# A change to a kernel

A Trainium2 kernel in Tile. Each change is traced through the code before it is run; then its result is given, and at the end why.

## The inputs

From the reference program:

~~~python
D_MODEL = 1024
BATCH = 1
SEQ = 512
DEPTH = 2
GRID_W = 64
CTX_LEN = 256
RWKV_WIDTH = D_MODEL // 2
HEAD_DIM = 64
RWKV_HEADS = RWKV_WIDTH // HEAD_DIM
LORA_W = 64
LORA_A = 64
LORA_G = 128
DECAY_SCALE = 0.606531
GN_EPS = 6.4e-4
RWKV_COLS = 3 * RWKV_WIDTH + 2 * LORA_W + 2 * LORA_A + LORA_G
RWKV_SPLITS = (RWKV_WIDTH, 2 * RWKV_WIDTH, 3 * RWKV_WIDTH, 3 * RWKV_WIDTH + LORA_W, 3 * RWKV_WIDTH + 2 * LORA_W,
               3 * RWKV_WIDTH + 2 * LORA_W + LORA_A, 3 * RWKV_WIDTH + 2 * LORA_W + 2 * LORA_A)
HYENA_WIDTH = D_MODEL // 2
HYENA_COLS = 3 * HYENA_WIDTH
FILTER_BANDS = 16
FILTER_EMB = 1 + 2 * FILTER_BANDS
FILTER_HIDDEN = 64
HYENA_MIN_DECAY = math.log(1e-2) / 1.5
HYENA_MAX_DECAY = math.log(1e-2) / 0.3
GATE_COLS = 2 * D_MODEL
PROJ_COLS = RWKV_COLS + HYENA_COLS + GATE_COLS
N_EXPERTS = 16
N_GROUPS = 4
EXPERTS_PER_GROUP = N_EXPERTS // N_GROUPS
TOP_K = 2
D_EXPERT = D_MODEL
MOE_BLOCK = 128
ALPHA = (2 * DEPTH) ** 0.25
LN_EPS = 1e-5
~~~

The reference program's inputs, by name, type and shape:

~~~text
x: float32 [1, 512, 1024]
c: float32 [1, 1024]
ctx: float32 [1, 256, 1024]
c_ctx: float32 [1024]
w_mod: float32 [2, 1024, 6144]
b_mod: float32 [2, 6144]
w_in: float32 [2, 1024, 5504]
rwkv_mu: float32 [2, 1920]
rwkv_w0: float32 [2, 2, 512]
rwkv_w2: float32 [2, 2, 64, 512]
rwkv_a0: float32 [2, 2, 512]
rwkv_a2: float32 [2, 2, 64, 512]
rwkv_g2: float32 [2, 128, 512]
rwkv_k_k: float32 [2, 512]
rwkv_k_a: float32 [2, 512]
rwkv_r_k: float32 [2, 512]
rwkv_lnx_g: float32 [2, 512]
rwkv_lnx_b: float32 [2, 512]
hy_conv_w: float32 [2, 3, 1536]
hy_conv_b: float32 [2, 1536]
hy_f_w1: float32 [2, 33, 64]
hy_f_b1: float32 [2, 64]
hy_f_w2: float32 [2, 64, 64]
hy_f_b2: float32 [2, 64]
hy_f_w3: float32 [2, 64, 64]
hy_f_b3: float32 [2, 64]
hy_f_wout: float32 [2, 64, 512]
hy_freq: float32 [2, 64]
hy_bias: float32 [2, 512]
w_branch: float32 [2, 2, 512, 1024]
w_out: float32 [2, 1024, 1024]
ln_g: float32 [2, 2, 1024]
ln_b: float32 [2, 2, 1024]
w_router: float32 [1024, 16]
router_bias: float32 [16]
w_gate: float32 [2, 16, 1024, 1024]
w_up: float32 [2, 16, 1024, 1024]
w_down: float32 [2, 16, 1024, 1024]
~~~

## The kernel

This version passes the check below. Parts that the changes do not touch are left out, as marked.

~~~python
import math
from contextlib import ExitStack
import numpy as np
import concourse.bass as bass
from concourse import mybir
F32 = mybir.dt.float32
F32R = mybir.dt.float32r
I32 = mybir.dt.int32
AF = mybir.ActivationFunctionType
ALU = mybir.AluOpType
AX = mybir.AxisListType
PSUM = bass.MemoryType.PSUM
DRAM = bass.MemoryType.DRAM
DS = 0.606531
ALPHA = 4.0 ** 0.25
LN_EPS = 1e-5
GN_EPS = 6.4e-4
NTOK, NCTX, NLAT = 768, 256, 512
CAPS = ([256] + [192] * 4 + [128] * 8 + [64] * 3, [256] + [128] * 8 + [64] * 7)
TURN = ([(0, 15, 14), (1, 13), (2, 5), (3, 6), (4, 7), (8,), (9,), (10,), (11,), (12,)],
        [(0, 15, 14), (1,), (13,), (2,), (12,), (3,), (11,), (4,), (10,), (5,), (6,), (7,), (8,), (9,)])
COMB = (0, 2, 4), (2, 4)
ACT_BUFS = 5
GATES, NPI, NPM = (10, 6), (1, 1), (3, 3)
MODS = (0, 1, 2, 3), ()
RAWB, GSB = (3, 4), (2, 2)
# ... lines 27 to 42 left out
NOVF = (most_overflow(CAPS[0], 2 * NTOK, NTOK), most_overflow(CAPS[1], 2 * NLAT, NLAT))
NSB = tuple(sum(-(-c // 128) for c in caps) for caps in CAPS)
P_BMOD, P_MU, P_W0, P_A0, P_KK, P_KA, P_RK, P_CW, P_CB, P_HB, P_LG, P_LB = 0, 48, 63, 71, 79, 83, 87, 91, 127, 139, 143, 147
NPAR = 151
IO_BLK, IO_THR, IO_TOK, IO_UP, IO_CAP = 256, 320, 328, 336, 464
CON_COLS = (("ident", 128), ("maskR", 384), ("scan", 512), ("cols", 6), ("i16", 256), ("bones", 128), ("sel4", 2))
def perm_channels():
    out = []
    for jp in range(2):
        for hf in range(2):
            for m in range(2):
                h = 2 * (2 * jp + m) + (1 - hf)
                out += list(range(64 * h, 64 * h + 64))
    return np.array(out)
# ... lines 57 to 70 left out
def shape_constants():
    C = {}
# ... lines 73 to 88 left out
    C["sel4"] = np.tile(np.concatenate([np.eye(2), np.eye(2), np.zeros((28, 2))], 0), (4, 1))
# ... lines 90 to 123 left out
class Rwkv:
    def __init__(self, tc, nc, C, pools, emit_ctx=True):
        self.tc, self.nc, self.C = tc, nc, C
        self.pools = pools
        self.emit_ctx = emit_ctx
    RING = 2
    AHEAD = 1
    CD = 0
    def ring(self, pool, i):
        for d in range(2):
            self.PT[d, i] = pool.tile([128, 8, 65], F32, name=f"P{d}{i}", tag=f"P{d}{i}")
            self.TT[d, i] = pool.tile([128, 2, 4, 2, 192], F32, name=f"T{d}{i}", tag=f"T{d}{i}")
    def setup(self):
        pool = self.pools['st']
        for i in range(1, self.RING):
            self.ring(pool, i)
        self.W = pool.tile([128, 16, 32], F32, name="W", tag="W")
        self.Us = [pool.tile([128, 2, 2, 4, 192], F32, name=f"U{i}", tag=f"U{i}") for i in range(self.RING)]
        self.PB, self.SB = [[pool.tile([128, 4, 128], F32, name=f"{n}{d}", tag=f"{n}{d}") for d in range(2)] for n in ("PB", "SB")]
    def fill(self, d, i):
        nc, C = self.nc, self.C
        nc.gpsimd.memset(self.PT[d, i][:, :, 0 if d == 0 else 64], 1.0)
        t = self.TT[d, i]
        idn = lambda h: C['ident'][64*h:64*h+64, None, None, 64*h:64*h+64].to_broadcast([64, 2, 4, 64])
        nc.scalar.copy(t[0:64, :, :, 0, 0:64], idn(0))
        nc.scalar.copy(t[64:128, :, :, 1, 128:192], idn(1))
        if not self.emit_ctx:
            nc.gpsimd.memset(t[64:128, :, :, 0, 64:128], 0.0)
            nc.gpsimd.memset(t[0:64, :, :, 1, 64:128], 0.0)
    def zeros(self):
        ms = self.nc.gpsimd.memset
        for d in range(2):
            for t in (self.PB[d], self.SB[d]):
                ms(t[0:64, :, 64:128], 0.0)
                ms(t[64:128, :, 0:64], 0.0)
        ms(self.W[:, :, 16:32], 0.0)
        if not self.emit_ctx:
            for t in self.Us:
                ms(t[0:64, :, :, :, 64:128].rearrange("p d c j x -> p (d c j) x"), 0.0)
                ms(t[64:128, :, :, :, 0:64].rearrange("p d c j x -> p (d c j) x"), 0.0)
    def front(self, B, d, i):
# ... lines 165 to 170 left out
        rkk = w.tile([128, 3, 4, 128], F32, name="rkk", tag="rkk")
        nc.sync.dma_start(rkk, C['rkk'][pr])
        rT, kT, kkT = rkk[:, 0], rkk[:, 1], rkk[:, 2]
        tw = w.tile([128, 4, 128], F32, name="tw", tag="tw")
        ta = w.tile([128, 4, 128], F32, name="ta", tag="ta")
        for (dst, wt, src, b) in ((tw, C['w2'], C['lw'], C['w0h']), (ta, C['a2'], C['la'], C['a0h'])):
            ps = pl['psl'].tile([128, 4, 128], F32, name="psl", tag="psl")
# ... lines 178 to 188 left out
        P = self.PT[d, i % self.RING]
        o = 1 if d == 0 else 0
        nc.scalar.activation(P[:, :, o:o+64], cum, AF.Exp, scale=-DS/2)
        iP = w.tile([128, 4, 128], F32, name="iP", tag="iP")
# ... lines 193 to 195 left out
        def jct(ap):
            return ap.rearrange("p j (c t) -> p j c t", t=64)
        def od(ap):
            return ap if d == 0 else ap[:, :, :, ::-1]
        TT = self.TT[d, i % self.RING]
        T = [TT[:, c] for c in range(2)]
# ... lines 202 to 211 left out
        kkiP, kiP, g, an = w.tile([128, 4, 128], F32, name="kkiP", tag="kkiP"), iP, w.tile([128, 4, 128], F32, name="g", tag="g"), ta
# ... lines 213 to 223 left out
    def back(self, B, d, i):
        nc, C, pl = self.nc, self.C, self.pools
        emit = self.emit_ctx or B['pr'][d] >= 2
        U, T, K2 = B['U'], B['T'][d], B['K2'][d]
        kE, kO = (slice(0, 64), slice(64, 128)) if i < self.RING else (slice(0, 128), slice(0, 128))
        for c in range(2):
            for jp in range(2):
                pE = pl['psm'].tile([128, 2, 256], F32, name="pE", tag="psm")
                pO = pl['psm'].tile([128, 2, 256], F32, name="pO", tag="psm")
                for jj in range(2):
                    j = 2*jp + jj
                    lE = K2[kE, c, j, 0]; lO = K2[kO, c, j, 1]
                    if emit:
                        nc.tensor.matmul(pE[:, jj, 0:192], lE, T[c][kE, j, 0, :], start=True, stop=True)
                        nc.tensor.matmul(pO[:, jj, 0:192], lO, T[c][kO, j, 1, :], start=True, stop=True)
                    else:
                        v3 = lambda ap: ap.rearrange("p (b t) -> p b t", t=64)[:, ::2, :]
                        nc.tensor.matmul(v3(pE[:, jj, 0:192]), lE, v3(T[c][kE, j, 0, :]), start=True, stop=True)
                        nc.tensor.matmul(v3(pO[:, jj, 0:192]), lO, v3(T[c][kO, j, 1, :]), start=True, stop=True)
                js = slice(2*jp, 2*jp+2)
                M = C['maskR'][:, d]
                b4 = lambda ap: ap.rearrange("p j (b t) -> p j b t", t=64)
                pE4 = pE.rearrange("p j (b t) -> p j b t", t=64); pO4 = pO.rearrange("p j (b t) -> p j b t", t=64)
                Ud = U[:, d, c]
                T4 = T[c].rearrange("p j h (b t) -> p j h b t", t=64)
                nc.scalar.copy(Ud[0:64, js, 0:64], pE[0:64, :, 0:64])
                nc.scalar.copy(T[c][64:128, js, 0, 0:64], pE[64:128, :, 0:64])
                nc.scalar.copy(Ud[64:128, js, 64:128], pO[64:128, :, 128:192])
                nc.scalar.copy(T[c][0:64, js, 1, 128:192], pO[0:64, :, 128:192])
                if emit:
                    me = M[:, 1:3].rearrange("p b t -> p (b t)")[:, None, :]; mo = M[:, 0:2].rearrange("p b t -> p (b t)")[:, None, :]
                    nc.vector.tensor_tensor(Ud[0:64, js, 64:192], pE[0:64, :, 64:192], me[0:64].to_broadcast([64, 2, 128]), ALU.mult)
                    nc.vector.tensor_tensor(T[c][64:128, js, 0, 64:192], pE[64:128, :, 64:192], me[64:128].to_broadcast([64, 2, 128]), ALU.mult)
                    nc.vector.tensor_tensor(T[c][0:64, js, 1, 0:128], pO[0:64, :, 0:128], mo[0:64].to_broadcast([64, 2, 128]), ALU.mult)
                    m1 = M[:, None, 1, :]; m0 = M[:, None, 0, :]
                    nc.vector.tensor_tensor(Ud[64:128, js, 0:64], pO[64:128, :, 64:128], m1[64:128].to_broadcast([64, 2, 64]), ALU.mult)
                    nc.vector.tensor_tensor(Ud[64:128, js, 128:192], pO[64:128, :, 0:64], m0[64:128].to_broadcast([64, 2, 64]), ALU.mult)
                else:
                    m0 = M[:, None, 0, :]
                    lo, hi = slice(0, 64), slice(64, 128)
                    for (dst, src, ps_) in ((Ud[0:64, js, 128:192], pE[0:64, :, 128:192], lo), (T[c][64:128, js, 0, 128:192], pE[64:128, :, 128:192], hi),
                                            (T[c][0:64, js, 1, 0:64], pO[0:64, :, 0:64], lo), (Ud[64:128, js, 128:192], pO[64:128, :, 0:64], hi)):
                        nc.vector.tensor_tensor(dst, src, m0[ps_].to_broadcast([64, 2, 64]), ALU.mult)
    def inverse(self, B):
        nc, C, pl = self.nc, self.C, self.pools
        U = B['U']
# ... lines 270 to 273 left out
        def fv(flat, off, dims):
            return bass.AP(tensor=flat.tensor, offset=flat[:, off:].offset, ap=[list(flat.ap[0])] + [[s, n] for s, n in dims])
        flat = lambda t: t.rearrange("p a b -> p (a b)")
        D = ip.tile([128, 16, 16], F32, name="D", tag="D")
        for i in range(2):
            S = ip.tile([128, 16, 32], F32, name="S", tag="S", bufs=2)
# ... lines 280 to 288 left out
        X = ip.tile([128, 16, 16], F32, name="X", tag="X")
        Df, Xf = flat(D), flat(X)
        tt(Xf, Df, C['i16'], ALU.add)
        tmp = ip.tile([128, 512], F32, name="tmp", tag="tmp")
        Tv = ip.tile([128, 64], F32, name="Tv", tag="Tv")
# ... lines 294 to 313 left out
        XF = ip.tile([128, 16, 32], F32, name="XF", tag="S", bufs=2)
        for a in range(2):
            nc.scalar.activation(XF[:, :, 16 * a:16 * a + 16], X, AF.Copy, scale=cols[:, 4 + a:5 + a])
        Z = ip.tile([128, 16, 32], F32, name="Z", tag="Z")
        nc.vector.transpose(Z.rearrange("p h (a t) -> p t h a", a=2), XF)
        ZT = ip.tile([128, 16, 32], F32, name="ZT", tag="ZT")
        nc.vector.transpose(ZT, Z)
        W = self.W
        psm = pl['psi']
        half = lambda h: slice(64 * h, 64 * h + 64)
        def psi(n, name):
            t = [psm.tile([128, 16, n], F32, name=name, tag=f"psi{h}") for h in range(pl['npi'])]
            return [t[0], t[-1]]
# ... lines 327 to 342 left out
        ZT = ip.tile([128, 16, 32], F32, name="ZT", tag="ZT")
        nc.vector.transpose(ZT, Z)
        WT = ip.tile([128, 16, 32], F32, name="WT", tag="S", bufs=2)
# ... lines 346 to 363 left out
    def new(self, n):
        fp = n
        bp = (1 - n) if n < 2 else 5 - (n - 2)
        return dict(T={}, P={}, K2={}, pr=(fp, bp))
    def load_V(self, d, chunk, R):
        nc, C = self.nc, self.C
        V = C['Vr' if d else 'Vd'][chunk]
        nc.sync.dma_start(R[64:128, :, 0, :], V[64:128])
        nc.sync.dma_start(R[0:64, :, 1, :], V[0:64])
    def start(self):
        nc = self.nc
        self.R = {}
        for d, ch in ((0, 0), (1, 3)):
            R = self.pools['R'].tile([128, 4, 2, 64], F32, name=f"R{d}", tag=f"R{d}")
            nc.vector.memset(R[0:64, :, 0, :], 0.0)
            nc.vector.memset(R[64:128, :, 1, :], 0.0)
            self.load_V(d, ch, R)
            self.R[d] = R
        self.seen = set()
    def order(self, d):
        return list(range(12)) if d == 0 else [3, 2, 1, 0] + list(range(11, 3, -1))
    def chain(self, B, step, n):
        nc, C, pl = self.nc, self.C, self.pools
        for d in range(2):
# ... lines 388 to 392 left out
            R = self.R[d]; T = B['T'][d][c]; U = B['U'][:, d, c]; P = B['P'][d]
# ... lines 394 to 396 left out
            pA = pl['psC'].tile([128, 2, 4, 64], F32, name="pA", tag=f"cA{x}")
            pB = pl['psC'].tile([128, 4, 128], F32, name="pB", tag=f"cB{x}")
# ... lines 399 to 403 left out
            PB, SB = self.PB[d], self.SB[d]
            for h in range(2):
                nc.scalar.copy(PB[hs[h], :, hs[h]], pA[hs[h], 0])
            last = pos == 11
            for j in range(4):
                for h in range(2):
                    for q in range(2):
                        if emit or q == h:
                            mm(pB[hs[q], j, hs[h]], T[:, j, h, ct[h][1 + q]], R[:, j, h],
                               start=(j == 0 and (h == 0 or not emit)), stop=False, skip_group_check=True)
            for j in range(4):
                for h in range(2):
                    mm(pA[hs[h], 1, j], U[:, j, 128:192], PB[:, j, hs[h]], start=True, stop=True)
            for h in range(2):
                nc.scalar.copy(SB[hs[h], :, hs[h]], pA[hs[h], 1])
            for j in range(4):
                if emit:
                    mm(pB[:, j], U[:, j, 0:128], SB[:, j], start=False, stop=(j == 3), skip_group_check=True)
                else:
                    for h in range(2):
                        mm(pB[hs[h], j, hs[h]], U[:, j, hs[h]], SB[:, j, hs[h]], start=False, stop=(j == 3 and h == 1), skip_group_check=True)
            pE, pO = pB[:, :, lo], pB[:, :, hi]
            if not last:
                Rn = pl['R'].tile([128, 4, 2, 64], F32, name=f"R{d}", tag=f"R{d}")
                self.load_V(d, seq[pos+1], Rn)
                li = 64 if d == 0 else 0
                Pv = P.rearrange("p (j c) t -> p j c t", c=2)[:, :, c, li:li+1]
                nc.vector.tensor_tensor(Rn[0:64, :, 0, :], pE[0:64], Pv[0:64].to_broadcast([64, 4, 64]), ALU.mult)
                nc.vector.tensor_tensor(Rn[64:128, :, 1, :], pO[64:128], Pv[64:128].to_broadcast([64, 4, 64]), ALU.mult)
                self.R[d] = Rn
            if emit:
                Y = C['Y'][:, chunk if self.emit_ctx else chunk - 4]
                if chunk in self.seen:
                    nc.vector.tensor_tensor(Y[64:128], pE[64:128], Y[64:128], ALU.add)
                    nc.vector.tensor_tensor(Y[0:64], pO[0:64], Y[0:64], ALU.add)
                else:
                    nc.scalar.copy(Y[64:128], pE[64:128])
                    nc.scalar.copy(Y[0:64], pO[0:64])
                    self.seen.add(chunk)
    def early(self):
        pool, ms = self.pools['hi'], self.nc.gpsimd.memset
        self.PT, self.TT = {}, {}
        self.ring(pool, 0)
        self.K2 = [pool.tile([128, 2, 4, 2, 2, 64], F32, name=f"K2{i}", tag=f"K2{i}") for i in range(2)]
        self.nk2 = 0
        self.B = [self.new(n) for n in range(6)]
        for d in range(2):
            self.fill(d, 0)
            self.front(self.B[0], d, 0)
            t = self.K2[d]
            ms(t[64:128, :, :, 0].rearrange("p c j q x -> p (c j) (q x)"), 0.0)
            ms(t[0:64, :, :, 1].rearrange("p c j q x -> p (c j) (q x)"), 0.0)
    def run(self):
        self.setup()
        B = self.B
        for n in range(6):
            B[n]['U'] = self.Us[n % self.RING]
        self.start()
        for n in range(6):
            for d in range(2):
                if d == 0 and n:
                    self.front(B[n], 1, n)
                elif d == 1 and n < 5:
                    self.front(B[n + 1], 0, n + 1)
                if n == 0 and d == 0:
                    self.zeros()
                if n == 0:
                    for i in range(1, self.RING):
                        self.fill(d, i)
                self.back(B[n], d, n)
                if d == 0 and n:
                    self.chain2(B[n - 1], n - 1)
            self.inverse(B[n])
    def chain2(self, B, n):
        for step in range(2):
            self.chain(B, step, n)
def f32(ap):
    return ap.bitcast(F32)
class Kern:
    def __init__(self, tc, A, dbg=None):
        self.tc, self.nc, self.A = tc, tc.nc, A
        self.dbg = dbg or {}
        self.stop = self.dbg.get("stop")
    def hilo(self, hi, lo, src):
        self.nc.scalar.copy(hi, src)
        self.nc.vector.tensor_tensor(lo, src, f32(hi), ALU.subtract)
    def mm3(self, out, lh, ll, rh, rl, first, last):
        mm = self.nc.tensor.matmul
        mm(out, lh, rh, start=first, stop=False)
        mm(out, lh, rl, start=False, stop=False)
        mm(out, ll, rh, start=False, stop=last)
    def dump(self, name, ap):
        if name in self.A:
            self.nc.sync.dma_start(self.A[name], ap)
    def run(self):
        with ExitStack() as st:
            self.g = st.enter_context(self.tc.tile_pool(name="glob", bufs=1))
            self.dr = st.enter_context(self.tc.tile_pool(name="dr", bufs=1, space=DRAM))
            self.setup()
            for l in range(2):
                self.layer(l)
                if self.stop and self.stop[1] == l:
                    break
    def gt(self, shape, name, dtype=F32):
        return self.g.tile(shape, dtype, name=name, tag=name)
    def dt_(self, shape, name, dtype=F32):
        return self.dr.tile(shape, dtype, name=name, tag=name)
    def setup(self):
        nc, A = self.nc, self.A
        self.C = C = {}
        cc = self.gt([128, 8, 2], "cc")
        nc.sync.dma_start(cc, A["cc"])
        par = self.gt([128, 2, NPAR], "par")
        nc.scalar.dma_start(par, A["par"].rearrange("l p n -> p l n"))
        con = self.gt([128, A["con"].shape[1]], "con")
        nc.scalar.dma_start(con, A["con"])
        o = 0
        for k, n in CON_COLS:
            C[k] = con[:, o:o + n]
            o += n
        C["maskR4"] = C["maskR"].rearrange("p (d b t) -> p d b t", d=2, b=3)
        self.par, self.dpar = [], []
        for l in range(2):
            p = par[:, l]
            d = self.gt([128, 43], f"dpar{l}")
            ts = nc.vector.tensor_scalar
            ts(d[:, 0:15], p[:, P_MU:P_MU + 15], -1.0, 1.0, ALU.mult, ALU.add)
            ts(d[:, 15:31], p[:, P_W0:P_W0 + 16], 0.5, None, ALU.mult)
            ts(d[:, 31:35], p[:, P_KA:P_KA + 4], -0.5, 1.0, ALU.mult, ALU.add)
            ts(d[:, 35:39], p[:, P_KA:P_KA + 4], 0.5, None, ALU.mult)
            ts(d[:, 39:43], p[:, P_KA:P_KA + 4], -1.0, 2.0, ALU.mult, ALU.add)
            self.par.append(p)
            self.dpar.append(d)
        self.c32 = self.gt([128, 8, 32], "c32")
        nc.vector.memset(self.c32, 0.0)
        nc.scalar.activation(self.c32[:, :, 0:2], cc, AF.Silu)
        self.modT = [self.gt([128, 16, 2], f"modT{l}") for l in range(2)]
        self.modrow = [self.dt_([2, 6144], f"modrow{l}") for l in range(2)]
        self.rkk = self.dt_([6, 128, 3, 4, 128], "rkk")
        self.Vd = self.dt_([12, 128, 4, 64], "Vd")
        self.Vr = self.dt_([12, 128, 4, 64], "Vr")
        self.bvd = self.dt_([128, 4, NTOK], "bvd")
# ... lines 546 to 553 left out
    def layer(self, l):
# ... lines 555 to 557 left out
        with ExitStack() as st:
            self.mix_st, self.lora_st = st.enter_context(ExitStack()), st.enter_context(ExitStack())
            self.mix = self.mix_st.enter_context(tc.tile_pool(name="mix", bufs=1, side="right"))
            self.lora = self.lora_st.enter_context(tc.tile_pool(name="lora", bufs=1, side="right"))
            with ExitStack() as s2:
                self.project(l, s2)
            if self.stop == ("B", l):
                return
            with ExitStack() as s2:
                self.rwkv(l, s2)
            if self.stop == ("C", l):
                return
            with ExitStack() as s2:
                self.merge(l, s2, st)
            if self.stop == ("D", l):
                return
            with ExitStack() as s2:
                self.moe(l, s2)
    def zero_overflow(self, pool):
        nc = self.nc
        zero = pool.tile([128, 512], F32, name="zero", tag="zero")
# ... lines 579 to 588 left out
    def mod(self, l, n, wr, sm, acc_, small, kk, dma, tag="mraw"):
        nc, C, A = self.nc, self.C, self.A
        acc = acc_()
        for k0 in range(0, 8, kk):
            raw = wr.tile([128, kk, 512], F32, name="mraw", tag=tag)
# ... lines 594 to 597 left out
        row = sm.tile([128, 512], F32, name="mrow", tag="mrow")
# ... lines 599 to 609 left out
        else:
            nc.tensor.matmul(p[0:2], C["sel4"], row, start=True, stop=True)
            b2 = sm.tile([2, 512], F32, name="mb", tag="mb")
# ... lines 613 to 617 left out
    def project(self, l, st):
# ... lines 619 to 621 left out
        pool = lambda name, bufs, **kw: st.enter_context(tc.tile_pool(name=name, bufs=bufs, **kw))
# ... lines 623 to 626 left out
        xin = s_in.enter_context(tc.tile_pool(name="xin", bufs=2))
        ps = pool("bps", 2, space=PSUM)
        s_pq = ExitStack()
        pq = s_pq.enter_context(tc.tile_pool(name="bpq", bufs=2, space=PSUM))
        if l == 0:
            mr, ms = (s_in.enter_context(tc.tile_pool(name=n, bufs=b)) for n, b in (("mraw", 4), ("msm", 1)))
            for i, n in enumerate((0, 2, 1, 3)):
                self.mod(0, n, mr, ms, lambda: pq.tile([128, 512], F32, name="hz", tag="hz"),
                         lambda: pq.tile([128, 512], F32, name="pq", tag="pq"), 4, (nc.sync, nc.scalar)[i % 2])
        self.lw = self.lora.tile([128, NTOK], F32, name="lw", tag="lw")
        self.la = self.lora.tile([128, NTOK], F32, name="la", tag="la")
        self.w2 = self.lora.tile([128, 512], F32, name="w2", tag="w2")
        self.a2 = self.lora.tile([128, 512], F32, name="a2", tag="a2")
        xh = xp.tile([128, 8, NTOK], F32R, name="xh", tag="xh")
        xl = xp.tile([128, 8, NTOK], F32R, name="xl", tag="xl")
        for s, tbs in ((1, (0, 1)), (0, (2, 3, 4, 5))):
            xb = {}
            for tb in tbs:
                xb[tb] = xin.tile([128, 1024], F32, name="xb", tag="xb", bufs=4)
# ... lines 646 to 648 left out
            for k in range(8):
                p = ps.tile([128, 512], F32, name="pl", tag="pl")
                for i, tb in enumerate(tbs):
                    nc.tensor.transpose(p[:, 128 * i:128 * i + 128], xb[tb][:, 128 * k:128 * k + 128], C["ident"])
                t = xin.tile([128, 512], F32, name="xt", tag="xt")
# ... lines 654 to 662 left out
        sr = s_rkv.enter_context(tc.tile_pool(name="bsr", bufs=2, side="right"))
        s_hp = ExitStack()
        tabs = {}
        def tables():
            hp = s_hp.enter_context(tc.tile_pool(name="hy", bufs=1))
            for g in segl:
                for nm in (("dftl", "idftl"), ("dftc", "idftc"))[g["s"]]:
                    shp = list(A[nm].shape)
                    hi, lo = (hp.tile(shp, F32R, name=nm + q, tag=nm + q) for q in "hl")
                    hs = shp[2] * shp[1] // 2
                    f_ = lambda t: t.rearrange("p k f -> p (k f)")
                    for q in range(2):
                        S = slice(q * hs, q * hs + hs)
                        tr = sg.tile([128, NTOK], F32, name="kk", tag="kk")
# ... lines 677 to 685 left out
        def mod_pools(*bufs):
            mp["p"] = [s_mod.enter_context(tc.tile_pool(name=q, bufs=b)) for q, b in zip(("gmr", "gms"), bufs)]
        def mod():
            self.mod(*next(todo), *mp["p"], lambda: pq.tile([128, 512], F32, name="hz", tag="hz"),
                     lambda: pq.tile([128, 512], F32, name="pq", tag="pq"), 2, nc.sync)
# ... lines 691 to 694 left out
        def step():
            f = next(steps, None)
            if f:
                f()
        def block(b, ctx):
            raw = wr.tile([128, 8, 128], F32, name="raw", tag="raw")
            (nc.sync if b % 2 == 0 else nc.scalar).dma_start(raw, A["w_in"][l, b])
            hi = wh.tile([128, 8, 128], F32R, name="hi", tag="hi")
            lo = wh.tile([128, 8, 128], F32R, name="lo", tag="lo")
            self.hilo(hi, lo, raw)
            pl = ps.tile([128, 512], F32, name="pl", tag="pl")
            px = ps.tile([128, 256], F32, name="px", tag="px") if ctx else None
            L, X = slice(256, 768), slice(0, 256)
# ... lines 708 to 720 left out
        def shift(b, pl, px, dst):
# ... lines 722 to 728 left out
            for p0, p1 in zip(cuts, cuts[1:]):
                P = slice(p0, p1)
# ... lines 731 to 742 left out
        def conv(h, pl, px, dst):
            cw = lambda i: par[:, P_CW + 12 * i + h:P_CW + 12 * i + h + 1]
            cb = par[:, P_CB + h:P_CB + h + 1]
            for p, a, n in ((pl, 256, 512), (px, 0, 256)):
                if p is None:
                    continue
                nc.scalar.activation(dst[:, a:a + n], p, AF.Identity, scale=cw(1), bias=cb)
                stt(dst[:, a + 1:a + n], p[:, 0:n - 1], cw(0), dst[:, a + 1:a + n], ALU.mult, ALU.add)
                stt(dst[:, a:a + n - 1], p[:, 1:n], cw(2), dst[:, a:a + n - 1], ALU.mult, ALU.add)
        T = slice(0 if on else 256, 768)
        segs = ((256, 512), (0, 256)) if on else ((256, 512),)
        full = ((256, 512), (0, 256))
        st_tile = lambda name: sg.tile([128, NTOK], F32, name=name, tag=name)
        for b, dst, fn in ((12, self.lw, AF.Tanh), (13, self.la, None), (14, st_tile("v"), AF.Sigmoid)):
# ... lines 757 to 759 left out
            if fn is not None:
                S = slice(0 if cx else 256, 768)
# ... lines 762 to 764 left out
        for j in range(4):
# ... lines 766 to 774 left out
            for a, n in full:
                p = pq.tile([128, 512], F32, name="pq", tag="pq")
# ... lines 777 to 786 left out
            tf, tb = (sr.tile([128, NTOK], F32, name=q, tag=q) for q in ("tf", "tb"))
            for d, dst in ((0, tf), (1, tb)):
                for a, n in segs:
                    p = pq.tile([128, 512], F32, name="pq", tag="pq")
# ... lines 791 to 797 left out
            rb = sr.tile([128, 128], F32, name="rb", tag="rb")
            nc.vector.tensor_scalar(rb, C["bones"], par[:, P_RK + j:P_RK + j + 1], None, ALU.mult)
            for a, n in segs:
                p = pq.tile([128, 512], F32, name="pq", tag="pq")
# ... lines 802 to 807 left out
            for rev, dd in ((False, self.Vd), (True, self.Vr)):
                vt = sr.tile([128, NTOK], F32, name="vt", tag="vt", bufs=1)
                if rev:
                    vr = sr.tile([128, NTOK], F32, name="vr", tag="vr", bufs=1)
                    nc.scalar.copy(vr, v[:, ::-1])
                for a, n in full:
                    p = pq.tile([128, 512], F32, name="pq", tag="pq")
# ... lines 815 to 829 left out
        hq = s_hy.enter_context(tc.tile_pool(name="hyq", bufs=1))
        for j in range(4):
# ... lines 832 to 837 left out
            for g in segl:
# ... lines 839 to 842 left out
                F = hq.tile([128, 3, 384], F32, name="F", tag="F", bufs=2)
                nc.scalar.dma_start(F[:, :, :hw], self.Fd[l][s][j])
                zf = hq.tile([128, 2, 256], F32, name="zf", tag="zf")
# ... lines 846 to 848 left out
                zh = hq.tile([128, 4, 128], F32R, name="zh", tag="zh")
                zl = hq.tile([128, 4, 128], F32R, name="zl", tag="zl")
                p = pq.tile([128, 4, 128], F32, name="hz", tag="hz")
# ... lines 852 to 855 left out
                Z = []
                for e in range(2):
                    p = pq.tile([128, 512], F32, name="hz", tag="hz")
# ... lines 859 to 862 left out
                Y, t1 = (hq.tile([128, 2, 384], F32, name=q, tag=q, bufs=1) for q in ("Y", "t1"))
# ... lines 864 to 869 left out
                yh = hq.tile([128, 6, 128], F32R, name="yh", tag="yh", bufs=1)
                yl = hq.tile([128, 6, 128], F32R, name="yl", tag="yl", bufs=1)
                for e in range(2):
                    p = pq.tile([128, 4, 128], F32, name="hz", tag="hz")
# ... lines 874 to 876 left out
                p = pq.tile([128, 2, 256], F32, name="hz", tag="hz")
                if s == 0:
# ... lines 879 to 882 left out
                    od = hq.tile([128, 256], F32, name="od", tag="od", bufs=1)
# ... lines 884 to 898 left out
        if GATES[l] < 16:
            self.s_gx = ExitStack()
            gx = self.s_gx.enter_context(tc.tile_pool(name="gx", bufs=1, side="right"))
            self.gx = gx.tile([128, 8, 768 - T.start], F32, name="gx", tag="gx")
# ... lines 903 to 924 left out
    def xsrc(self, l, tb):
        if l == 0:
            return self.A["ctx"][128 * tb:128 * tb + 128] if tb < 2 else self.A["x"][128 * (tb - 2):128 * (tb - 2) + 128]
        return self.xd[tb]
    def rwkv_early(self, l):
        C, tc = self.C, self.tc
        st = self.rw_st = ExitStack()
        pool = lambda name, bufs, **kw: st.enter_context(tc.tile_pool(name=name, bufs=bufs, side="right", **kw))
        pools = dict(hi=pool("rhi", 1), w=pool("rw", 1), psm=pool("rpm", NPM[l], space=PSUM), psl=pool("rpl", 1, space=PSUM))
        dp = self.dpar[l]
        c = dict(rkk=self.rkk, Vd=self.Vd, Vr=self.Vr, lw=self.lw, la=self.la, w2=self.w2, a2=self.a2, w0h=dp[:, 15:23], a0h=dp[:, 23:31],
                 ka0=dp[:, 31:35], ka1=dp[:, 35:39], ident=C["ident"], maskR=C["maskR4"], scan=C["scan"], cols=C["cols"], i16=C["i16"])
        self.rw = Rwkv(tc, self.nc, c, pools, emit_ctx=self.ctx_on)
        self.rw.early()
    def rwkv(self, l, st):
# ... lines 940 to 943 left out
        pool = lambda name, bufs, s=st, **kw: s.enter_context(tc.tile_pool(name=name, bufs=bufs, **kw))
# ... lines 945 to 948 left out
        Y = self.Y = rw.C["Y"] = self.mix.tile([128, 12 - T0 // 64, 4, 64], F32, name="Y", tag="Y")
# ... lines 950 to 954 left out
        for j in range(GATES[l], 16):
            raw = []
            for h in range(2):
                raw.append(gr.tile([128, 4, 128], F32, name="raw", tag="raw", bufs=RAWB[l]))
                nc.sync.dma_start(raw[h], A["w_in"][l, 27 + j][:, 4 * h:4 * h + 4])
            for a, n in segs:
                p = gp.tile([128, 512], F32, name="gp", tag="gp")
                for k in range(8):
                    nc.tensor.matmul(p[:, :n], raw[k // 4][:, k % 4], self.gx[:, k, a - T0:a - T0 + n], start=k == 0, stop=k == 7)
                gs = gr.tile([128, 512], F32, name="gs", tag="gs", bufs=GSB[l])
# ... lines 965 to 975 left out
        self.m = yp.tile([128, 8, NTOK], F32, name="m", tag="m")
        s_gq = ExitStack()
        gq = pool("gq", 1, s_gq, side="right")
        gs, gb = (gq.tile([128, 4, NTOK], F32, name=q, tag=q) for q in ("gs", "gb"))
# ... lines 980 to 983 left out
        g2 = sg.tile([128, 4, 128], F32, name="g2", tag="wb")
# ... lines 985 to 991 left out
        def norm(sl, q):
            y = Y[:, slice(sl.start - T0 // 64, sl.stop - T0 // 64, sl.step)]
            sq = spare[:, 512 * q:512 * q + 512].rearrange("p (n j x) -> p n j x", n=2, j=4)
            mu, va = (sg.tile([128, 2, 4], F32, name=q, tag=q) for q in ("mu", "va"))
# ... lines 996 to 1009 left out
        for b in range(4):
            for a, n in segs:
                p = self.pb.tile([128, 512], F32, name="pb", tag="pb")
                S = slice(a, a + n)
# ... lines 1014 to 1022 left out
        for jp in range(2):
            for cg in range(0 if on else 1, 3):
                p = ps.tile([128, 4, 128], F32, name="pt", tag="pt")
# ... lines 1026 to 1040 left out
    def operand(self, pool, k, name):
        return [pool.tile([128, k, NTOK], F32R, name=name + q, tag=name + q) for q in "hl"]
    def branch(self, l, i, sg):
# ... lines 1044 to 1047 left out
        for db in range(8):
            w = sg.tile([128, 4, 128], F32, name="wb", tag="wb")
            nc.sync.dma_start(w, A["w_branch"][l, db][:, i])
            hi, lo = (sg.tile([128, 4, 128], F32R, name=q, tag=q) for q in ("hi", "lo"))
            self.hilo(hi, lo, w)
            gt = sg.tile([128, NTOK], F32, name="gt", tag="gt")
            nc.sync.dma_start(gt[:, T0:], self.gd[8 * i + db][:, T0:])
            for a, n in ((256, 512), (0, 256)) if self.ctx_on else ((256, 512),):
                S = slice(a, a + n)
                p = self.pb.tile([128, 512], F32, name="pb", tag="pb")
# ... lines 1058 to 1067 left out
    def merge(self, l, st, outer):
        nc, C, A, tc = self.nc, self.C, self.A, self.tc
        on = self.ctx_on
        pool = lambda s, name, bufs, **kw: s.enter_context(tc.tile_pool(name=name, bufs=bufs, **kw))
# ... lines 1072 to 1078 left out
        wr, wh = pool(s_mg, "oraw", 2), pool(s_mg, "ohl", 4)
        with ExitStack() as s2:
            self.branch(l, 0, pool(s2, "dst", 2))
        self.yp_st.close()
        self.mix_st.close()
        self.xp = outer.enter_context(tc.tile_pool(name="xs", bufs=1, side="right"))
        self.xs = self.xp.tile([128, 6, 1024], F32, name="xs", tag="xs")
        if l == 0 and MODS[0]:
            self.mm_st = ExitStack()
            self.mm = [self.mm_st.enter_context(tc.tile_pool(name=q, bufs=b, side="right")) for q, b in (("mmr", 3), ("mms", 1))]
# ... lines 1089 to 1092 left out
        for s in ((0, 1) if on else (0,)):
            for ch in (2, 3, 4):
                rows[s, ch] = rp.tile([128, 1024], F32, name=f"row{s}{ch}", tag=f"row{s}{ch}")
                nc.scalar.dma_start(rows[s, ch], self.mrow(l, s, ch))
        lng, lnb = (rp.tile([128, 1024], F32, name=q, tag=q) for q in ("lng", "lnb"))
        nc.scalar.dma_start(lng, A["ln_g"][l, 0][None, :].to_broadcast([128, 1024]))
        nc.scalar.dma_start(lnb, A["ln_b"][l, 0][None, :].to_broadcast([128, 1024]))
        wrt = rp.tile([128, 8, 16], F32, name="wrt", tag="wrt")
# ... lines 1101 to 1106 left out
        for s in ((0, 1) if on else (0,)):
            t = sg.tile([128, 1024], F32, name="h_", tag="h_")
# ... lines 1109 to 1113 left out
        def load(h, q):
            w = wr.tile([128, 2, 512], F32, name="wo", tag="wo")
            nc.sync.dma_start(w, A["w_out"][l, 256 * q:256 * q + 256, 512 * h:512 * h + 512].rearrange("(k p) f -> p k f", p=128))
            oh = wh.tile([128, 2, 512], F32R, name="oh", tag="oh")
            ol = wh.tile([128, 2, 512], F32R, name="ol", tag="ol")
            self.hilo(oh, ol, w)
            return oh, ol
        def product(p, tb, q, w):
            K = slice(128 * tb, 128 * tb + 128)
            for i in range(2):
                k = 2 * q + i
                self.mm3(p, mh[:, k, K], ml[:, k, K], w[0][:, i], w[1][:, i], k == 0, k == 7)
        def evacuate(p, tb, h):
            H = slice(512 * h, 512 * h + 512)
            t = sg.tile([128, 512], F32, name="t", tag="t")
            tt(t, p, rows[1 if tb < 2 else 0, 2][:, H], ALU.mult)
            stt(self.xs[:, tb, H], self.xs[:, tb, H], ALPHA, t, ALU.mult, ALU.add)
        p = {tb: po.tile([128, 512], F32, name="po", tag="po") for tb in tbs}
# ... lines 1132 to 1138 left out
        for tb in tbs:
            p = po.tile([128, 512], F32, name="po", tag="po")
# ... lines 1141 to 1146 left out
            h_ = sg.tile([128, 1024], F32, name="h_", tag="h_")
# ... lines 1148 to 1150 left out
            hT = sg.tile([128, 8, 128], F32, name="hT", tag="hT")
            for q in range(2):
                p = ps.tile([128, 4, 128], F32, name="ph", tag="ph")
# ... lines 1154 to 1157 left out
            p = ps.tile([128, 16], F32, name="plg", tag="plg")
# ... lines 1159 to 1165 left out
        if l == 0 and MODS[0]:
            for n in MODS[0]:
                self.mod(1, n, *self.mm, lambda: po.tile([128, 512], F32, name="po", tag="po"),
                         lambda: ps.tile([128, 512], F32, name="ph", tag="ph"), 4, nc.sync)
# ... lines 1170 to 1174 left out
    def mrow(self, l, s, ch):
        r = self.modrow[l][s, 1024 * ch:1024 * ch + 1024]
        return r[None, :].to_broadcast([128, 1024])
    def moments(self, sg, src):
        nc = self.nc
        bs = sg.tile([128, 2, 6], F32, name="bs", tag="bs")
        for h in range(2):
            nc.vector.bn_stats(bs[:, h], src[:, 512 * h:512 * h + 512])
        ag = sg.tile([128, 2], F32, name="ag", tag="ag")
        nc.vector.bn_aggr(ag, bs)
        rs = sg.tile([128, 2], F32, name="rs", tag="rs")
        nc.vector.tensor_scalar(rs[:, 0:1], ag[:, 1:2], LN_EPS, None, ALU.add)
        nc.vector.reciprocal(rs[:, 0:1], rs[:, 0:1])
        nc.scalar.activation(rs[:, 0:1], rs[:, 0:1], AF.Sqrt)
        return ag[:, 0:1], rs[:, 0:1]
    def normalise(self, sg, dst, src):
        mu, rs = self.moments(sg, src)
        nm = sg.tile([128, 1], F32, name="nm", tag="nm")
        self.nc.vector.tensor_scalar(nm, mu, rs, -1.0, ALU.mult, ALU.mult)
        self.nc.scalar.activation(dst, src, AF.Identity, bias=nm, scale=rs)
    def filter_steps(self, l, ps):
        return [f for s in range(2 if l == 0 else 1) for f in self.filter_steps1(l, s, ps)]
    def filter_steps1(self, l, s, ps):
# ... lines 1198 to 1205 left out
        pool = lambda st, name, bufs: v[st].enter_context(tc.tile_pool(name=name, bufs=bufs))
        bank = lambda: ps.tile([128, 512], F32, name="hz", tag="hz")
        def start():
            one = pool("st", "f1", 1)
            v["fh"], v["fl"] = (one.tile([128, nb, 512], F32R, name=q, tag=q) for q in ("fh", "fl"))
            v["rn"] = one.tile([128, 4], F32, name="rn", tag="rn")
            v["F"] = pool("st", "fF", 2)
            f2 = v["f2"] = pool("s2", "f2", 1)
            v["h"] = f2.tile([33, n], F32, name="ze", tag="ze")
            nc.sync.dma_start(v["h"], A["zemb"][:, ho:ho + n])
            fw = v["fw"] = f2.tile([64, 3, 64], F32, name="fw", tag="fw")
# ... lines 1217 to 1219 left out
            v["fo"] = f2.tile([64, 512], F32, name="fo", tag="fo")
            nc.sync.dma_start(v["fo"], A["hy_f_wout"][l])
            v["fb"] = f2.tile([64, 4], F32, name="fb", tag="fb")
            nc.sync.dma_start(v["fb"], A["fvec"][l])
            v["ones"] = f2.tile([128, 2], F32, name="ones", tag="ones")
            nc.vector.memset(v["ones"], 1.0)
        def mlp(i):
# ... lines 1227 to 1229 left out
            K = 33 if i == 0 else 64
            h = f2.tile([64, n], F32, name=f"hn{i}", tag="hn", bufs=2)
            q = f2.tile([64, n], F32, name="q", tag="q")
# ... lines 1233 to 1242 left out
        def taps():
            f2 = v["f2"]
            pn = ps.tile([128, 512], F32, name="pq", tag="pq")[:, 0:8 * nb].rearrange("p (c b o) -> p c b o", c=4, o=2)
            for b in range(nb):
                dec = f2.tile([128, 512], F32, name="dec", tag="dec", bufs=2)
# ... lines 1248 to 1258 left out
        def part(q):
# ... lines 1260 to 1262 left out
            tr, th, tl = (v["w"].tile([128, nb, hw], d, name=x, tag=x) for x, d in (("tr", F32), ("th", F32R), ("tl", F32R)))
            nc.scalar.dma_start(tr, A[tab][:, :, q * hw:q * hw + hw])
            self.hilo(th, tl, tr)
            for c in range(4):
                p = bank()[:, :hw]
                K = slice(128 * c, 128 * c + 128)
                for b in range(nb):
                    self.mm3(p, fh[:, b, K], fl[:, b, K], th[:, b], tl[:, b], b == 0, b == nb - 1)
                F = v["F"].tile([128, hw], F32, name="F", tag="F")
# ... lines 1272 to 1284 left out
    def route_setup(self):
        nc, A = self.nc, self.A
        R = self.rt = lambda shape, name, dt=F32: self.xp.tile(shape, dt, name=name, tag=name)
# ... lines 1288 to 1297 left out
    def route(self, t0, t1):
# ... lines 1299 to 1301 left out
        Q = lambda shape, name: self.rt(shape, f"{name}.{t0}")
# ... lines 1303 to 1316 left out
        G = 4 * nb
# ... lines 1318 to 1358 left out
    def moe(self, l, st):
        nc, C, A, tc = self.nc, self.C, self.A, self.tc
        on = self.ctx_on
        pool = lambda s, name, bufs, **kw: s.enter_context(tc.tile_pool(name=name, bufs=bufs, **kw))
# ... lines 1363 to 1368 left out
        NB = nsb + novf
        rt = pool(st, "rt", 1, side="right")
        wr = pool(st, "eraw", 5)
        R = lambda shape, name, dt=F32: rt.tile(shape, dt, name=name, tag=name)
# ... lines 1373 to 1385 left out
        with ExitStack() as s2:
            tp = pool(s2, "rtmp", 1)
            ps = pool(s2, "rps", 1, space=PSUM)
            Q = lambda shape, name: tp.tile(shape, F32, name=name, tag=name)
# ... lines 1390 to 1392 left out
            pt = ps.tile([128, nb, 16], F32, name="pt", tag="pt")
            nc.tensor.matmul(pt.rearrange("p b e -> p (b e)"), self.on1, b2, start=True, stop=True)
            pc = ps.tile([128, nb, 16], F32, name="pc", tag="pc")
# ... lines 1396 to 1463 left out
            pi = ps.tile([128, NB], F32, name="pi", tag="pi")
            for i in range(2):
# ... lines 1466 to 1470 left out
                for b in range(nb):
                    nc.tensor.matmul(pi, o1[:, b], o2[:, b], start=(i + b == 0), stop=(i == 1 and b == nb - 1))
            nc.vector.tensor_copy(idx, pi)
            nc.vector.tensor_copy(nov, sp[:, 31:32])
# ... lines 1475 to 1487 left out
        with ExitStack() as s2:
            P = dict(wh=pool(s2, "ehl", 5), x=pool(s2, "ex", 2), a=pool(s2, "ea", 2), pg=pool(s2, "epg", 2, space=PSUM), wr=wr)
# ... lines 1490 to 1499 left out
            def ahead(g):
                for r in groups[g]:
                    xs[r] = self.gather(P, units[r])
            for g, ranks in enumerate(groups):
# ... lines 1504 to 1507 left out
                for c in range(6):
                    if c == 4 and g + 1 < len(groups):
                        ahead(g + 1)
                    for e in todo:
# ... lines 1512 to 1514 left out
            with tc.For_i(0, n_over, 1) as i:
                ev = nc.sync.value_load(oex[0:1, bass.ds(i, 1)], min_val=0, max_val=15)
                ci = P["x"].tile([128, 1], I32, name="ci", tag="ci")
# ... lines 1518 to 1522 left out
        with ExitStack() as s2:
            sg = pool(s2, "cst", 2, side="right")
            blocks, y = range(b0, 6), {}
            for i in range(2):
                for tb in blocks:
                    y[tb, i] = sg.tile([128, 1024], F32, name=f"y{i}", tag=f"y{i}", bufs=6)
                    nc.gpsimd.indirect_dma_start(out=y[tb, i], out_offset=None, in_=self.yd[0:128 * NB],
                                                 in_offset=bass.IndirectOffsetOnAxis(ap=slot[:, i, tb:tb + 1], axis=0))
            if l == 0 and MODS[1]:
                mps = pool(s2, "mps", 2, space=PSUM)
                for n in MODS[1]:
                    self.mod(1, n, wr, sg, *(lambda q=q: mps.tile([128, 512], F32, name=q, tag=q) for q in ("ma", "mb")), 4, nc.sync, "raw")
            for tb in blocks:
# ... lines 1536 to 1551 left out
                nc.sync.dma_start(self.xd[tb] if l == 0 else A["out"][128 * (tb - 2):128 * (tb - 2) + 128], b)
                if l == 0 and f"d_x2" in A:
                    nc.sync.dma_start(A["d_x2"][:, tb], b)
    def gather(self, P, units):
        nc = self.nc
        xs = []
        for rows, idx, out in units:
            xg = P["x"].tile([128, 1024], F32, name="xg", tag="xg")
            nc.gpsimd.indirect_dma_start(out=xg[0:rows], out_offset=None, in_=self.hd, in_offset=bass.IndirectOffsetOnAxis(ap=idx, axis=0))
            t, part, n = self.transposed(P, rows, lambda k: xg[0:rows, 128 * k:128 * k + 128], "x", len(units) > 1 or rows == 128)
            for q in range(n):
                part(q)
            xs.append(t)
        return xs
    def transposed(self, P, rows, src, name, split):
        n = 4
        if split:
            t = P["x"].tile([128, 8, 2, rows], F32R, name=name, tag=name + str(rows), bufs=2 if rows == 128 else 1)
        else:
            t = P["x"].tile([128, 8, rows], F32, name=name, tag=name + "f", bufs=2)
        def part(q):
            p = P["pg"].tile([128, n, rows], F32, name="pt", tag="pt")
            for i in range(n):
                self.nc.tensor.transpose(p[:, i], src(n * q + i), self.C["ident"][0:rows, 0:rows])
            K = slice(n * q, n * q + n)
            if split:
                self.hilo(t[:, K, 0], t[:, K, 1], p)
            else:
                self.nc.scalar.copy(t[:, K], p)
        return t, part, 8 // n
    def expert(self, l, P, ev, units, xs):
# ... lines 1583 to 1585 left out
        def chunk(c, ops, after):
            acc = [P["pg"].tile([128, 512], F32, name="acc", tag="acc", bufs=6) for u in units]
            for s2 in range(2):
                raw = P["wr"].tile([128, 4, 512], F32, name="raw", tag="raw")
                nc.sync.dma_start(raw, A["w_exp"][l, bass.ds(ev, 1), c, :, 4 * s2:4 * s2 + 4].rearrange("o p k f -> p (o k) f"))
                for s in range(2):
# ... lines 1592 to 1598 left out
                    hi = P["wh"].tile([128, 2, 512], F32R, name="hi", tag="hi")
                    lo = P["wh"].tile([128, 2, 512], F32R, name="lo", tag="lo")
                    self.hilo(hi, lo, src)
                    for (rows, _, _), a, op in zip(units, acc, ops):
                        for i in range(2):
                            f1, e1 = f and i == 0, e and i == 1
                            if rows == 128:
                                self.mm3(a, op[:, k + i, 0], op[:, k + i, 1], hi[:, i], lo[:, i], f1, e1)
# ... lines 1607 to 1616 left out
        def total(rows, a):
            if rows == 128:
                return a
            t = P["a"].tile([64, 512], F32, name="sum", tag="y", bufs=3)
            nc.scalar.copy(t, a[64:128])
            tt(t, a[0:64], t, ALU.add)
            return t
        act = {}
        parts = [self.transposed(P, rows, lambda k, u=u: act[u][:, 128 * (k % 4):128 * (k % 4) + 128], "a", split) for u, (rows, _, _) in enumerate(units)]
        def gate(g):
            for u, (rows, _, _) in enumerate(units):
                act[u] = P["a"].tile([128, 512], F32, name="act", tag="act", bufs=ACT_BUFS)[0:rows]
                nc.scalar.activation(act[u], total(rows, g[u]), AF.Silu)
        def up(h):
            def f(acc):
                for u, (rows, _, _) in enumerate(units):
                    tt(act[u], total(rows, acc[u]), act[u], ALU.mult)
                    parts[u][1](h)
            return f
        def down(h):
            def f(acc):
                for u, (rows, _, out) in enumerate(units):
                    H = slice(512 * h, 512 * h + 512)
                    y = total(rows, acc[u])
                    if rows == 128:
                        y = P["a"].tile([128, 512], F32, name="y", tag="y", bufs=3)
                    if l == 1:
                        tt(y, acc[u] if rows == 128 else y, self.grow[0:rows, H], ALU.mult)
                    elif rows == 128:
                        nc.scalar.copy(y, acc[u])
                    nc.scalar.dma_start(out[:, H], y)
# ... lines 1648 to 1656 left out
    def flush(self):
        f, self.after = self.after, None
        if f:
            f()
_NAMES = ["x", "ctx", "cc", "par", "w_mod", "b_mod", "w_in", "w2", "a2", "g2", "w_branch", "w_out", "ln_g", "ln_b", "w_router", "router_bias",
          "w_exp", "hy_f_w1", "hy_f_w2", "hy_f_w3", "hy_f_wout", "fvec"]
def layout(inputs):
    I = {k: np.asarray(v) for k, v in inputs.items()}
    a = np.ascontiguousarray
    D = {}
# ... lines 1667 to 1696 left out
def kernel(**inputs):
# ... lines 1698 to 1702 left out
    for k, v in {**layout(inputs), **shape_constants()}.items():
        arrays["in_" + k] = v
        A[k] = nc.dram_tensor("in_" + k, v.shape, mybir.dt.from_np(v.dtype), kind="ExternalInput").ap()
    A["out"] = nc.dram_tensor("out_0", (NLAT, 1024), F32, kind="ExternalOutput").ap()
    with tile.TileContext(nc) as tc:
        Kern(tc, A).run()
    r = run_bass_kernel_spmd(nc, [arrays], core_ids=[0])
    return r.results[0]["out_0"].reshape(1, NLAT, 1024)
~~~

## The check

Each version is built for the chip and then run in the instruction-level simulator with its race detector on. The run must end, and the outputs must be finite and agree with the reference within bounds. A version can fail by a data race, a semaphore race, a deadlock, NaN or inf, wrong values, a read of memory that it has not written, or a refusal by the build. The simulator fills memory that was never written with NaN and refuses most reads of bytes that still belong to an earlier tile. Tile gives a tile its slot at its first write; tiles of one tag take their slots in the order in which the code first writes them, while other ready work may be reordered; a deadlock over slots is found when the kernel is built. The race detector takes semaphore waits and drains, with what follows from them, as order. Queue order serves between TensorE's matmuls and transposes, except in the row-tile case below; on another engine it does not order a compute instruction's write after an earlier compute instruction's read, whatever the distance. It also counts as data races, when nothing orders them, two engines on one PSUM bank and 32-partition quadrant, reads included; two matmuls from different row tiles of one tiling mode into one bank and quadrant; and two Pool instructions in which different Q7 cores both read or both write the same 16 partitions, the cores being counted from each operand's start partition. A wait on an engine's compute instruction covers its earlier compute instructions. Most reads of SBUF or PSUM bytes last written under another tensor's name are refused, padding included.

## Change 1, to the kernel above

~~~diff
--- before.py
+++ after.py
@@ -471,7 +471,7 @@
                     for i in range(1, self.RING):
                         self.fill(d, i)
                 self.back(B[n], d, n)
-                if d == 0 and n:
+                if d == 1 and n:
                     self.chain2(B[n - 1], n - 1)
             self.inverse(B[n])
     def chain2(self, B, n):
~~~

### Trace

1. The diff has one hunk, in `Rwkv.run`. `if d == 0 and n:` becomes `if d == 1 and n:`, so `self.chain2(B[n - 1], n - 1)` is emitted in the second pass of the `d` loop instead of the first. Buffers touched by the move: `TT[d, i]`, `PT[d, i]`, `Us[i]`, `PB`, `SB`, the `R` tiles, the `psC` banks and `Y`. No shape, tag or index changes.

2. Emission order before, for n=1: `front(B[1], 1, 1)`, `back(B[1], 0, 1)`, `chain2(B[0], 0)`, `front(B[2], 0, 2)`, `back(B[1], 1, 1)`, `inverse(B[1])`. After: `front(B[1], 1, 1)`, `back(B[1], 0, 1)`, `front(B[2], 0, 2)`, `back(B[1], 1, 1)`, `chain2(B[0], 0)`, `inverse(B[1])`. The chain of block 0 thus moves behind the front of block 2, direction 0.

3. Does that front share storage with the block the chain still has to read? `RING = 2`, and `front` takes `P = self.PT[d, i % self.RING]` and `TT = self.TT[d, i % self.RING]`. For i=2, d=0 these are `PT[0, 0]` and `TT[0, 0]`, the very tiles that `front(B[0], 0, 0)` filled. They are allocated once, by `ring`, under tags such as `P00` and `T00`; no new tile() call is made per block, so there is no rotation to a fresh slot.

4. What does the front write there? The printed line `nc.scalar.activation(P[:, :, o:o+64], cum, AF.Exp, scale=-DS/2)` replaces the 64 decay columns of `PT[0, 0]`, for all eight (j, c) rows, by those of block 2. The writes into `T` are in left-out lines and not needed for what follows.

5. What does the chain read? `P = B['P'][d]` and `T = B['T'][d][c]`. The assignment into `B['P']` is left out, but `ring` gives the only printed `P` storage, two tiles per direction. For direction 0, `li = 64`, and `Pv = P.rearrange(...)[:, :, c, li:li+1]` reads column 64, the last of the columns 1 to 64 that the Exp writes with `o = 1`. `nc.vector.tensor_tensor(Rn[0:64, :, 0, :], pE[0:64], Pv[0:64]...)` then multiplies the state of block 0 by the decay of block 2. Tile orders accesses as the code emits them, so it puts the read after the overwrite, reliably.

6. Middle trip, n=3: `front(B[4], 0, 4)` writes slot 4 % 2 = 0, then `chain2(B[2], 2)` reads slot 0. The same clobber. At n=4, `front(B[5], 0, 5)` writes slot 1 before `chain2(B[3], 3)` reads slot 1. At n=5 the branch `elif d == 1 and n < 5` is false, so `chain2(B[4], 4)` sees its own data. Direction-0 blocks 0 to 3 of six are affected, in both layers.

7. Is direction 1 affected? `front(B[n], 1, n)` writes slot n % 2, while the chain reads (n-1) % 2. The next writer of that slot is `front(B[n + 1], 1, n + 1)` in the following trip, after the moved call. Direction 1 keeps its data.

8. Does `U` survive? `back(B[n], 1, n)` writes `Us[n % 2]` and the chain reads `Us[(n-1) % 2]`; the other slot. `inverse(B[n])` uses `B['U']` of n and still follows the chain. `U` is sound, which leaves block n-1's `U` combined with block n+1's decay.

9. Could the wrong bytes be unwritten or refused? `PT[0, 0]` is fully written under its own name: `fill` sets column 0 to 1.0 and the Exp sets columns 1 to 64. No tile has been released. A refused read is not the failure.

10. Is there a race or deadlock instead? Every access is to a tracked tile, so Tile adds the waits for the new order. `front` and `back` take `w`, `psl` and `psm` tiles and the chain takes `psC` and `R`. No printed line makes a front wait for a slot held until the later chain. Order between them is only emission order, with no cycle.

11. Do the values become non-finite? The Exp result is a decay for the same channels at another chunk, with the same `DS/2` scale, so the state is scaled by a mismatched but ordinary factor. Nothing printed divides by it in the chain. Infinity cannot be excluded wholly, since the range of `cum` is left out, but it is not indicated.

12. Does the error reach the output? The state `Rn` goes into the next chunk and through `pB` into `Y`, by `nc.scalar.copy(Y[64:128], pE[64:128])` or the add. The decays depend on the tokens through `lw`, so they differ between blocks; eight of twelve chunks of the forward scan are computed with foreign operands.

13. Weighing: the certain fault is the two-slot ring being overwritten before its last reader, on every schedule. The build and the run should end cleanly, and the comparison should fail with finite, wrong values.

Verdict before the run: it gives wrong values (chance of passing: 3 in 100).

### Result

The version produced NaN or inf.

~~~text
NonfiniteError: pB_21026 has 59 nan elements, 0.360107421875%
~~~

## Trying a fix

Steps 3 to 6 name the fault: the direction-0 front of block n+1 overwrites the two-slot ring before block n-1's chain. The 59 NaN in `pB_21026`, 0.3601% of 16384 or one [128, 128] product, are likely mismatched states that overflowed. The front must follow the moved chain.

~~~diff
--- before.py
+++ after.py
@@ -464,6 +464,4 @@
                 if d == 0 and n:
                     self.front(B[n], 1, n)
-                elif d == 1 and n < 5:
-                    self.front(B[n + 1], 0, n + 1)
                 if n == 0 and d == 0:
                     self.zeros()
@@ -474,4 +472,6 @@
                 if d == 1 and n:
                     self.chain2(B[n - 1], n - 1)
+                if d == 1 and n < 5:
+                    self.front(B[n + 1], 0, n + 1)
             self.inverse(B[n])
     def chain2(self, B, n):
~~~

The chain stays behind both `back` calls, and the direction-0 front of block n+1 now follows it, so slot (n+1) % 2 has lost its last reader before it is rewritten. The fronts keep their own order, as do the backs, so `K2` should alternate as before. No tile or bank is added. The remaining risk is a schedule-dependent hazard or a use in the left-out front lines; neither is indicated. Chance of passing: 90 in 100.

The patched version passed the check.

The run confirms that emitting the direction-0 front after the chain cures the fault with the chain left in the second pass; how NaN arose stays unshown, and the patched version was not run on a chip. It gives up that front's place before `back(B[n], 1, n)`, at n=0 needlessly. "one [128, 128] product": a 64 × 4 × 64 half read fits equally. "must follow": a third slot, if SBUF has room for it, is another, untried way. The `K2` remark guesses at left-out lines.

## Why change 1 failed

The deciding rule comes from Tile: dependencies follow emission order, so a read emitted after an overwrite waits for it and takes the new data. Before the change, `if d == 0 and n:` put the chain ahead of that front. The path to NaN is likely: `iP` and `kiP` suggest an inverse decay that foreign `P` and `T` no longer cancel. A chip would be harmed: the program orders the wrong data.

The trace in hindsight. The fault in steps 3 to 6 is right; the class is wrong. Step 11 went wrong: "the state is scaled by a mismatched but ordinary factor. Nothing printed divides by it in the chain." The size of the factor was assumed. `scale=-DS/2`, the 64-token span, the tile `iP` and the names `kiP` and `kkiP` suggested that decay and inverse decay have to match across `P`, `T` and `U`. A mismatch repeated over eight chunks, each feeding `Rn` to the next, should have put overflow ahead of finite error.

Step 4 also set aside the writes into `T` as "not needed for what follows". They matter: `mm(pB[hs[q], j, hs[h]], T[:, j, h, ct[h][1 + q]], R[:, j, h], ...)` feeds `pB`. Step 13's "finite" fell with step 11. The exact range of `cum` is not printed, so the overflow stays an inference.

To carry over. When a consumer moves past a producer that rewrites the ring slot it still has to read (here `i % self.RING` with two slots), the overwrite is certain. Then ask whether the swapped operands are a decay and its inverse inside a recurrence, because a mismatch there can overflow rather than stay finite.
